# A change to a kernel

A Trainium2 kernel in raw Bass. Each change is traced through the code before it is run; then its result is given, and at the end why.

## The inputs

From the reference program:

~~~python
D_MODEL = 1024
BATCH = 1
SEQ = 512
DEPTH = 1
CHUNK = 64
N_META = 16
Q_BLOCK = 128
EPS = 1e-6
GLA_HEADS = 4
GLA_DK = 64
GLA_DV = 128
GLA_GATE_RANK = 16
GLA_TAU = 16.0
GLA_QK = GLA_HEADS * GLA_DK
GLA_VW = GLA_HEADS * GLA_DV
MLA_HEADS = 4
MLA_Q_RANK = 256
MLA_KV_RANK = 128
MLA_NOPE = 128
MLA_ROPE = 64
MLA_V = 128
MLA_OUT = MLA_HEADS * MLA_V
ROPE_BASE = 10000.0
D_MIX = GLA_VW + MLA_OUT
IN_WIDTHS = (GLA_QK, GLA_QK, GLA_VW, GLA_VW, GLA_GATE_RANK, MLA_Q_RANK, MLA_KV_RANK, MLA_ROPE)
D_IN = sum(IN_WIDTHS)
N_GROUPS = 8
EXPERTS_PER_GROUP = 8
N_EXPERTS = N_GROUPS * EXPERTS_PER_GROUP
TOP_K = 2
D_EXPERT = 512
MOE_BLOCK = 128
HG_HEADS = 8
HG_DK = 64
HG_DV = 64
HG_WIDTH = HG_HEADS * HG_DK
CONV_WIDTH = 512
CONV_K = 3
N_BRANCH = 2
PEER_HEADS = 8
PEER_NKEYS = 128
PEER_N = PEER_NKEYS * PEER_NKEYS
PEER_QDIM = 256
PEER_HALF = PEER_QDIM // 2
PEER_TOPK = 16
PEER_BLOCK = 128
IN_SPLITS = [HG_WIDTH] * 4 + [CONV_WIDTH] * 3 + [N_BRANCH * D_MODEL]
def setup_inputs(seed=0):
    out = dict(first_inputs(seed))
    for name, value in second_inputs(seed + 1).items():
        if name != "x":
            out[name + "_2"] = value
    return out
def setup_inputs(seed=0):
    import zlib
    import numpy as np
    out = dict(_drawn_inputs(seed))
    spreads = {}
    factors = {'mla_q_norm': 4.65,
     'mla_kv_norm': 3.791,
     'router_group_b': 11.61,
     'router_expert_b': 12.656,
     'hg_lb_logits_2': 4.142,
     'hg_out_norm_g_2': 12.171,
     'norm_final_g_2': 23.859,
     'gla_b_a': 3.236,
     'gla_out_norm': 6.238,
     'ffn_norm': 3.574,
     'norm_ffn_g_2': 10.805}
    for name, (base, spread) in spreads.items():
        noise = np.random.default_rng([zlib.crc32(name.encode()), seed]).standard_normal(out[name].shape)
        drawn = base * np.exp(spread * noise) if base else spread * noise
        out[name] = __import__('jax').numpy.asarray(drawn.astype(out[name].dtype))
    for name, factor in factors.items():
        out[name] = (out[name] * factor).astype(out[name].dtype)
    return out
~~~

## The kernel

This version passes the check below. Parts that the changes do not touch are left out, as marked.

~~~python
import math
from contextlib import ExitStack
import numpy as np
import concourse.bass as bass
from concourse import mybir
F32 = mybir.dt.float32
U32 = mybir.dt.uint32
I32 = mybir.dt.int32
ACT = mybir.ActivationFunctionType
ALU = mybir.AluOpType
AX = mybir.AxisListType
P = 128
D = 1024
KD = D // P
# ... lines 15 to 17 left out
NT = SEQ // P
# ... lines 19 to 21 left out
HT = SEQ // 2
FIRST, SECOND = slice(META, META + HT), slice(META + HT, L)
# ... lines 24 to 37 left out
KH = HG_W // P
PEER_H, NKEYS, TOPK = 8, 128, 16
RING = 10
# ... lines 41 to 44 left out
    at = 0
# ... lines 46 to 54 left out
        self.engine, self.sem, self.n = engine, sem, 0
# ... lines 56 to 59 left out
class Core:
# ... lines 61 to 64 left out
    def sem(self, name):
        self.sems.append(self.nc.alloc_semaphore(name=name))
        return self.sems[-1]
    def lasting(self, name):
        return self.nc.alloc_semaphore(name="lasting_" + name)
# ... lines 70 to 73 left out
    def sb(self, name, shape, dt=F32):
        return self.stack.enter_context(self.nc.sbuf_tensor("sb_" + name, shape, dt))
# ... lines 76 to 85 left out
    def sb(self, name, shape, dt=F32):
        return self.stack.enter_context(self.core.nc.sbuf_tensor(f"{self.name}_{name}", shape, dt))
    def sem(self, name):
        return self.core.sem(f"{self.name}_{name}")
# ... lines 90 to 93 left out
        self.rows = core.sb("rows", [P, KD, 512])
# ... lines 95 to 111 left out
    core.ident = core.sb("ident", [P, P])
# ... lines 113 to 115 left out
FIRST_JOBS = ("T11", "T0", "T1", "T2", "T3", "V4", "V0", "V1", "V2", "V3", "MU", "T10", "T8", "T9", "T4", "T5",
# ... lines 117 to 121 left out
def first_mixer(core, A, y):
    nc, ps, vec, ident = core.nc, core.psum, core.vec, core.ident
    PAIRS, NC, HALF = 2, SEQ // CHUNK, L // 2
# ... lines 125 to 161 left out
        p_ps, mx, ex, pn, t_ps, t_out, pv_ps, pv_out = (
            st.sem(n) for n in ("psc", "mx", "ex", "pn", "tp", "to", "pvp", "pvo"))
        w_tile, w_ready, w_used, turns = core.w.tiles, core.w.ready, core.w.summed, core.w.turns
        core.w.turns += len(FIRST_TILES) // U
        at = {name: n for n, name in enumerate(FIRST_JOBS)}
# ... lines 167 to 576 left out
                        dve.scalar_tensor_tensor(out=xn[:, k, c], in0=h[:, k, c], scalar=vec[:, VEC["mix"]][:, k:k + 1],
                                                 in1=n_rs[:, c], op0=ALU.mult, op1=ALU.mult).then_inc(xn_ready, 1)
# ... lines 579 to 683 left out
                def normalize(n):
                    dve.wait_ge(ex, n + 1)
                    step(dve.reciprocal(stat[:, 3, n:n + 1], stat[:, 2, n:n + 1]))
                    c = keys_of(n)
                    dve.tensor_scalar(prob[:, n % 3, 0:c], prob[:, n % 3, 0:c], stat[:, 3, n:n + 1], None, ALU.mult).then_inc(pn, 1)
# ... lines 689 to 694 left out
def route(core, A, y, wr, landed, gathered, T_rows, gates, block_tok, spill):
    nc, ps, ident, h = core.nc, core.psum, core.ident, core.h
    NS = SPILL + 1
# ... lines 698 to 704 left out
        rows = core.w.rows[:].rearrange("p (i b) c -> p i (b c)", b=2)
# ... lines 706 to 717 left out
        ex = st.sb("ex", [P, NS + 1])
# ... lines 719 to 724 left out
        pick, both = room(0, [2, NT, N_EXPERTS]), room(512, [NT, N_EXPERTS])
# ... lines 726 to 954 left out
def experts(core, A, wr, landed, gathered, got, work, T_rows, Y_rows, block_tok, spill):
    nc, ps, ident = core.nc, core.psum, core.ident
    F, RING, PAIRS = D_EXPERT, MOE_RING, N_EXPERTS // 2
# ... lines 958 to 970 left out
        used = [st.sem(n) for n in ("gate", "up", "down")]
# ... lines 972 to 1015 left out
        def result_out(act, u, n, wait):
            act.wait_ge(used[DOWN], n + 1)
            act.wait_ge(stored[u], wait)
            for b in range(2):
                act.activation(yo[:, u, b * 512:(b + 1) * 512], ps[:, 6 + b], ACT.Copy).then_inc(yo_ready, 1)
# ... lines 1021 to 1143 left out
    nc, ps, ident, vec, h, xn = core.nc, core.psum, core.ident, core.vec, core.h, core.y
# ... lines 1145 to 1153 left out
        (weighed, mixed, t_ps, added, squared, gains_ready, summed, plain, inv4, root4) = (
            st.sem(n) for n in ("weighed", "mixed", "tps", "added", "sq", "gains", "sum", "plain", "inv4", "root4"))
# ... lines 1156 to 1205 left out
                def add(i):
                    dve.wait_ge(t_ps, i + 1)
                    dve.tensor_tensor(tile(h, i), tile(h, i), ps[:, 2 * i:2 * i + 2].rearrange("p b (k c) -> p (b k) c", c=P),
                                      ALU.add).then_inc(added, 1)
# ... lines 1210 to 1262 left out
    conv = [A["w_in2b"][part * KH + p] for p in range(KH) for part in (1, 2, 0)]
# ... lines 1264 to 1271 left out
def second_mixer(core, A, ya1, halo):
    nc, ps, vec, ident = core.nc, core.psum, core.vec, core.ident
    NC, NL = SEQ // CHUNK, len(LEVELS) + 1
    with core.stage("mix2") as st:
# ... lines 1276 to 1286 left out
        ga = st.sb("ga", [P, KD, SEQ])
        eb, kd = ga[:, 0:KH], ga[:, KH:KD]
        F = st.sb("F", [P, 2, KH, SEQ])
        Q, K = st.sb("Q", [P, 2, KH, SEQ]), st.sb("K", [P, 2, KH, SEQ])
# ... lines 1291 to 1309 left out
        FQG, GA, CONV, GB, BR, OUT = 0, 12, 20, 32, 40, 48
# ... lines 1311 to 1314 left out
        with nc.Block() as block:
# ... lines 1316 to 1330 left out
            def _(pe):
                def product(n):
                    pe.wait_ge(w_ready[n % U], 16 * (turns + n // U + 1))
                    turn = bank_turn(n)
# ... lines 1335 to 1355 left out
                def updates():
                    pe.wait_ge(kt_out, NT)
                    pe.wait_ge(copied, 2 * KH + NT)
                    for j in range(NC - 1):
                        i, r = j // 2, slice(CHUNK * (j % 2), CHUNK * (j % 2) + CHUNK)
                        for hd in range(HG_H):
                            c = slice(HG_D * hd, HG_D * hd + HG_D)
                            o = slice(HG_D * (hd % 2), HG_D * (hd % 2) + HG_D)
                            at = (j // 2 % 2) * 256 + (hd // 2) * HG_D
                            last = nc.tensor.matmul(ps[o, 2 * (j % 2) + j // 4, at:at + HG_D], kdt[r, i, c], v[r, i, c], start=True, stop=True)
                    last.then_inc(u_ps, 1)
                def level(n, tiles=range(NT)):
# ... lines 1368 to 1372 left out
                    for i in tiles:
# ... lines 1374 to 1377 left out
                        for hd in range(HG_H):
                            r = slice(64 * (hd % 2), 64 * (hd % 2) + 64)
                            kk = K[r, n % 2, hd // 2, c] if n < NL - 1 else k[r, hd // 2, c]
# ... lines 1381 to 1384 left out
                def outputs():
                    pe.wait_ge(s_out, 2 * NL * NT)
                    for p in range(KH):
                        for i in range(NT):
                            for half in range(2):
# ... lines 1390 to 1393 left out
                                for j in (2 * i, 2 * i + 1):
                                    last = nc.tensor.matmul(ps[r, p, j * CHUNK:(j + 1) * CHUNK], state[r, p, j],
                                                            qe[r, p, j * CHUNK:(j + 1) * CHUNK], start=False, stop=j % 2 == 1,
                                                            skip_group_check=True)
                        last.then_inc(o_ps, 1)
                def sums(p):
# ... lines 1400 to 1584 left out
            def _(dve):
# ... lines 1586 to 1646 left out
                for j in range(NC - 1):
                    at = (j // 2 % 2) * 256
# ... lines 1649 to 1697 left out
                dve.sem_inc(next_inv, 1)
# ... lines 1699 to 1701 left out
QUERIES = 2 * PEER_H
# ... lines 1703 to 1722 stand in the diff
    if name == "query":
        return A["w_query"][m % QUERIES]
# ... lines 1725 to 1729 left out
def peer(core, A, late, halo, out):
    nc, ps, ident, h = core.nc, core.psum, core.ident, core.h
    hn = core.y
# ... lines 1733 to 1741 stand in the diff
        q = st.sb("q", [P, 2, HT])
        near = st.sb("near", [P, H, 2, 2 * NKEYS])
# ... lines 1744 to 1748 left out
        square = st.sb("square", [P, 2, K * K])
        cand, cand2, hit = square[:, 0], square[:, 1], square[:].rearrange("p s (a b) -> p s a b", b=K)
# ... lines 1751 to 1762 stand in the diff
        hr = core.w.rows[:].rearrange("p (i b) c -> p i (b c)", b=2)
# ... lines 1764 to 1794 stand in the diff
                def result_out(i):
                    sp.wait_ge(done, i + 1)
# ... lines 1797 to 1812 stand in the diff
                    sp.dma_start(out[NT - 1][:, 512 * c:512 * (c + 1)], res[:, 512 * c:512 * (c + 1)]).then_inc(saved, 16)
                sp.wait_ge(saved, 16 * NT + 16)
            @block.gpsimd
            def _(pool):
                for n in range(NT * PICKS):
                    g, slot = n // K, n % RING
                    i, j = tile_of(g), head_of(g) * K + n % K
# ... lines 1820 to 1826 stand in the diff
            @block.tensor
            def _(pe):
# ... lines 1829 to 1832 left out
                def query(m):
# ... lines 1834 to 1837 left out
                    if m == QUERIES:
                        pe.wait_ge(hn_ready, 1)
                    for k in range(KD):
# ... lines 1841 to 1873 stand in the diff
                                         start=k % 4 == 0, stop=False, skip_group_check=True)
# ... lines 1875 to 1914 left out
                def late_sum():
                    pe.wait_ge(added, KD)
                    pe.wait_ge(late_sq, KD)
# ... lines 1918 to 1945 stand in the diff
                            late_sum()
                        elif name == "conv":
# ... lines 1948 to 1950 left out
                        elif m < OUT:
                            branches(m - BR)
# ... lines 1953 to 1971 stand in the diff
                    n = place_of["query", 2 * r + 1]
# ... lines 1973 to 1975 left out
                    act.activation(q[:].rearrange("p s c -> p (s c)"), ps[:, 4], ACT.Copy).then_inc(q_out, 1)
# ... lines 1977 to 1983 stand in the diff
                    act.wait_ge(w_used[n % U], turns + n // U + 1)
                    if x >= 3:
                        act.wait_ge(conv_done, x // 3)
                    act.activation(conv_c, ps[:, 6, 0:HT], ACT.Copy).then_inc(conv_copied, 1)
                def gate_out(m):
                    n = place_of["late", m]
                    act.wait_ge(w_used[n % U], turns + n // U + 1)
                    act.activation(ga[:, m] if m < KD else gb[:, m - KD], ps[:, 6 + m % 2, 0:HT], ACT.Copy).then_inc(gated, 1)
                def sigmoids(n):
                    act.wait_ge(gated, KD * (n + 1))
                    t, ready = ((ga, sig_a), (gb[:], sig_b))[n]
                    act.activation(t, t, ACT.Sigmoid).then_inc(ready, 1)
# ... lines 1996 to 2022 stand in the diff
                    if i >= 1:
                        act.wait_ge(saved, 16 * i)
                    act.activation(res.rearrange("p (b c) -> p b c", b=2),
                                   ps[:, BANK[i]:BANK[i] + 2], ACT.Square, accum_out=stat[:, i, 0:1]).then_inc(squared, 1)
                    act.wait_ge(meaned, i + 1)
                    act.activation(stat[:, i, 3:4], stat[:, i, 2:3], ACT.Sqrt).then_inc(rooted, 1)
                def last_gelu(x):
# ... lines 2030 to 2042 stand in the diff
                    act.wait_ge(saved, 16 * i)
                    for c in range(2):
                        act.wait_ge(half_sum, c + 1)
                        act.activation(res[:, 512 * c:512 * (c + 1)], ps[:, BANK[i] + c], ACT.Square,
                                       accum_out=tail[:, c:c + 1]).then_inc(half_squared, 1)
# ... lines 2048 to 2090 stand in the diff
                last_squares()
            @block.vector
            def _(dve):
                step = Chain(dve, own)
                dve.tensor_tensor(hn[:, :, 0:HT], hn[:, :, 0:HT], first_rs.unsqueeze(1).to_broadcast([P, KD, HT]), ALU.mult).then_inc(scaled, 1)
# ... lines 2096 to 2107 left out
                def experts_found(g):
# ... lines 2109 to 2113 left out
                    dve.sem_inc(e_in, 1)
                def picks_found(g):
                    i, h = tile_of(g), head_of(g)
                    step(dve.tensor_copy(idf[:], idx[:]))
                    step(dve.tensor_scalar(part[:, 0], pos[:], 4, None, ALU.logical_shift_right))
                    step(dve.tensor_scalar(part[:, 1], pos[:], K - 1, None, ALU.bitwise_and))
                    step(dve.tensor_copy(pf[:], part[:]))
                    if g == 0:
                        dve.wait_ge(loaded, 32)
                    flat = hit.rearrange("p s a b -> p (s a) b")
                    step(dve.tensor_tensor(flat, pf[:].rearrange("p s k -> p (s k)").unsqueeze(2).to_broadcast([P, 2 * K, K]),
# ... lines 2125 to 2156 stand in the diff
                    dve.wait_ge(half_squared, 1)
# ... lines 2158 to 2164 left out
                    for c in range(2):
                        dve.scalar_tensor_tensor(out=res[:, 512 * c:512 * (c + 1)], in0=ps[:, BANK[i] + c],
                                                 scalar=stat[:, i, 3:4], in1=gain[:, 512 * c:512 * (c + 1)],
                                                 op0=ALU.mult, op1=ALU.mult).then_inc(done, 1)
# ... lines 2169 to 2177 stand in the diff
                    step(dve.tensor_scalar(stat[:, i, 1:2], stat[:, i, 0:1], 1.0 / D, EPS, ALU.mult, ALU.add))
                    step(dve.reciprocal(stat[:, i, 2:3], stat[:, i, 1:2]))
                    dve.sem_inc(meaned, 1)
                    dve.wait_ge(rooted, i + 1)
                    for c in range(2):
                        last = dve.scalar_tensor_tensor(out=res[:, 512 * c:512 * (c + 1)], in0=ps[:, BANK[i] + c],
                                                        scalar=stat[:, i, 3:4], in1=gain[:, 512 * c:512 * (c + 1)],
                                                        op0=ALU.mult, op1=ALU.mult)
                    step(last)
                    dve.sem_inc(done, 1)
                def convolved(p):
                    n, w = place_of["conv", 3 * p + 2], core.vec[:, VEC["conv"]]
                    dve.wait_ge(conv_copied, p + 1)
                    dve.wait_ge(w_used[n % U], turns + n // U + 1)
                    dve.tensor_copy(cc[:, 0:2], halo[:, p])
                    step(dve.tensor_tensor(cc[:, 2:], conv_c, ps[:, 7, 0:HT], ALU.mult))
                    step(dve.tensor_scalar(yb1[:, p], cc[:, 2:], w[:, 2 * KH + p:2 * KH + p + 1], None, ALU.mult))
                    for back in (1, 2):
                        tap = (2 - back) * KH + p
                        step(dve.scalar_tensor_tensor(out=yb1[:, p], in0=cc[:, 2 - back:2 - back + HT], scalar=w[:, tap:tap + 1], in1=yb1[:, p],
                                                      op0=ALU.mult, op1=ALU.add))
                    dve.tensor_tensor(yb1[:, p], yb1[:, p], ps[:, 7, HT:], ALU.mult).then_inc(conv_done, 1)
                def merge(m):
                    n = place_of["late", BR + m]
                    if m == 0:
                        dve.wait_ge(sig_a, 1)
                        dve.wait_ge(sig_b, 1)
                    dve.wait_ge(w_used[n % U], turns + n // U + 1)
                    dve.tensor_tensor(ga[:, m], ga[:, m], ps[:, 6 + m % 2, 0:HT], ALU.mult)
                    step(dve.tensor_tensor(gb[:, m], gb[:, m], ps[:, 6 + m % 2, HT:], ALU.mult))
                    dve.tensor_tensor(ga[:, m], ga[:, m], gb[:, m], ALU.add).then_inc(merged, 1)
                def add(m):
                    n = place_of["late", OUT + m]
                    dve.wait_ge(w_used[n % U], turns + n // U + 1)
                    dve.tensor_tensor(h[:, m, SECOND], h[:, m, SECOND], ps[:, 6 + m % 2, 0:HT], ALU.add).then_inc(added, 1)
                def normalize():
                    dve.wait_ge(late_ss, 1)
                    step(dve.tensor_scalar(mean, ps[:, 6, 0:HT], 1.0 / D, EPS, ALU.mult, ALU.add))
                    step(dve.reciprocal(mean, mean))
                    dve.sem_inc(late_inv, 1)
                def normalized():
# ... lines 2219 to 2223 left out
                    dve.sem_inc(hn_ready, 1)
                for g in range(2):
# ... lines 2226 to 2254 stand in the diff
        core = Core(nc, stack)
# ... lines 2256 to 2259 left out
        with core.stage("second") as st:
            late = st.sb("late", [P, 2, KH, HT])
# ... lines 2262 to 2272 left out
def constants():
# ... lines 2274 to 2293 left out
    c["reset_main"] = np.broadcast_to(starts[MAIN], (P, SEQ))
# ... lines 2295 to 2300 stand in the diff
    order = np.zeros(P, np.float32)
    for slot in range(P):
# ... lines 2303 to 2365 left out
~~~

## The check

Each version is built for the chip and then run in the instruction-level simulator with its race detector on. The run must end, and the outputs must be finite and agree with the reference within bounds. A version can fail by a data race, a semaphore race, a deadlock, NaN or inf, wrong values, a read of memory that it has not written, or a refusal by the build. The simulator fills memory that was never written with NaN and refuses most reads of bytes that still belong to an earlier tile.

## Change 1, to the kernel above

~~~diff
--- before.py
+++ after.py
@@ -1703,20 +1703,24 @@
 GA, GB, BR, OUT = (KD * n for n in range(4))
 LATE = 4 * KD
 JOBS_AT = {}
+FAN, PART = 4, 32
+BATCH = FAN
+BATCHES = NT * PEER_H * TOPK // BATCH
+PER = TOPK // BATCH
 def _jobs():
-    for g in range(10):
-        JOBS_AT.setdefault(8 * g, []).append(("query", 6 + g))
-        if g % 2:
-            JOBS_AT.setdefault(8 * g + 4, []).append(("scores", 3 + g // 2))
+    for r in range(3, PEER_H):
+        JOBS_AT.setdefault(PER * (r - 3), []).append(("query", 2 * r))
+        JOBS_AT.setdefault(PER * (r - 3) + 1, []).append(("query", 2 * r + 1))
+        JOBS_AT.setdefault(PER * (r - 3) + 2, []).append(("scores", r))
     for j in range(3 * KH + LATE):
-        JOBS_AT.setdefault(4 + 7 * j // 4, []).append(("conv", j) if j < 3 * KH else ("late", j - 3 * KH))
-    JOBS_AT.setdefault(82, []).append(("late_sum", 0))
+        JOBS_AT.setdefault(2 + 7 * j // 8, []).append(("conv", j) if j < 3 * KH else ("late", j - 3 * KH))
+    JOBS_AT.setdefault(41, []).append(("late_sum", 0))
     for h in range(PEER_H):
-        JOBS_AT.setdefault(92 + 16 * h, []).append(("query", QUERIES + 2 * h))
-        JOBS_AT.setdefault(96 + 16 * h, []).append(("query", QUERIES + 2 * h + 1))
-        JOBS_AT.setdefault(100 + 16 * h, []).append(("scores", PEER_H + h))
-    for b, job in ((90, ("rows", 2)), (94, ("rows", 3)), (98, ("residual", 2)), (128, ("residual", 3))):
-        JOBS_AT.setdefault(b, []).append(job)
+        JOBS_AT.setdefault(46 + PER * h, []).append(("query", QUERIES + 2 * h))
+        JOBS_AT.setdefault(47 + PER * h, []).append(("query", QUERIES + 2 * h + 1))
+        JOBS_AT.setdefault(48 + PER * h, []).append(("scores", PEER_H + h))
+    JOBS_AT.setdefault(52, []).append(("residual", 2))
+    JOBS_AT.setdefault(76, []).append(("residual", 3))
 _jobs()
 TILES_ORDER = [("query", m) for m in range(2, 6)] + [job for b in sorted(JOBS_AT) for job in JOBS_AT[b] if job[0] in ("query", "conv", "late")]
 def late_weights(A, name, m):
@@ -1733,9 +1737,9 @@
     xn = core.y[:, :, HT:]
     H, K = PEER_H, TOPK
     LOW = -3.0e38
-    PICKS, BATCH, GROUPS = H * K, 2, 2 * NT * PEER_H // 2
-    BATCHES, PER = NT * PICKS // BATCH, K // BATCH
-    DIAGS = 4
+    PICKS, GROUPS = H * K, NT * PEER_H
+    TILE = PICKS // BATCH
+    BLOCKS = 4
     with core.stage("peer") as st:
         ring = st.sb("ring", [P, RING, 2 * D])
         keys = st.sb("keys", [P, 2 * H, NKEYS])
@@ -1751,12 +1755,13 @@
         top, pos = st.sb("top", [P, K]), st.sb("pos", [P, K], U32)
         part, pf = st.sb("part", [P, 2, K], U32), st.sb("pf", [P, 2, K])
         found = st.sb("found", [P, 2, K])
-        which = st.sb("which", [P, K])
         ex, sums = st.sb("ex", [P, 2, K]), st.sb("sums", [P, GROUPS, 2])
+        own_pick = st.sb("own_pick", [P, 2, 2, K])
         pick = st.sb("pick", [P, NT, PICKS], U32)
         gate, dots = st.sb("gate", [P, NT, PICKS]), st.sb("dots", [P, NT, PICKS])
-        acts, mix = st.sb("acts", [P, DIAGS, BATCH]), st.sb("mix", [P, DIAGS, BATCH])
-        diag = st.sb("diag", [P, DIAGS, BATCH, P])
+        acts, mix = st.sb("acts", [P, BLOCKS, BATCH]), st.sb("mix", [P, BLOCKS, BATCH])
+        block_of = st.sb("block", [P, BLOCKS, BATCH, PART])
+        spread = st.sb("spread", [P, PART])
         stat = st.sb("stat", [P, NT, 4])
         cc, conv_c = gb[:, 0:2].rearrange("p k c -> p (k c)")[:, 0:2 + HT], gb[:, 2]
         conv_copied, conv_done = st.sem("convc"), st.sem("convd")
@@ -1764,31 +1769,39 @@
         gain = gb[:, 0:KD // 2].rearrange("p k c -> p (k c)")
         res = late[:, 0].rearrange("p k c -> p (k c)")
         ya1, yb1 = late[:, 0], late[:, 1]
-        ga = hr[:, 2:4].rearrange("p i (k c) -> p (i k) c", c=HT)
+        ga = h[:, :, FIRST]
         sqn = gb
         mean, rs = ya1[:, 0], ya1[:, 1]
         place_of = {job: n for n, job in enumerate(TILES_ORDER)}
         first_keys, first_q, first_rs, _ = first_search(core)
         scaled = st.sem("scaled")
-        BANK = (0, 2, 6, 0)
+        BANK = (0, 2, 0, 2)
+        ROW_BANKS = ((0, 1, 2, 3, 6, 7), (4,), (6, 7), (6, 7))
         (loaded, own, q_out, s_ps, s_out, r_ps, r_out, picked, e_in, e_out, dotted, gelued, mixed, diagonal, spent,
          squared, meaned, rooted, done, saved, gain_in, gated, sig_a, sig_b, merged, added, late_sq, late_ss, late_inv,
          late_root, hn_ready) = (
             st.sem(n) for n in ("ld", "own", "qo", "sp", "so", "rp", "ro", "pick", "ei", "eo", "dot", "gelu", "mix",
                                 "diag", "spent", "sq", "mean", "root", "done", "saved", "gain", "gated", "sga", "sgb", "merged", "added", "lsq", "lss", "linv",
             "lroot", "hn"))
+        which_ready, gate_ready, turned, taken = (st.sem(n) for n in ("which", "gatev", "turned", "taken"))
         landed = [st.sem(f"row{n}") for n in range(RING)]
         half_sum, half_squared = st.sem("hsum"), st.sem("hsq")
         tail = st.sb("tail", [P, 4])
         LAST = BATCHES - 1
+        SQUARES_AT = (47, 2 * TILE + 2, 3 * TILE + 2)
         w_ready, w_used, turns = core.w.ready, core.w.summed, core.w.turns
         def tile_of(g):
-            return 2 * (g // (2 * H)) + g % 2
+            return g // H
         def head_of(g):
-            return g % (2 * H) // 2
+            return g % H
         def place(b):
             g = b // PER
             return tile_of(g), head_of(g) * K + b % PER * BATCH
+        SCORED = [("scores", r) for r in range(3)]
+        for b in range(BATCHES):
+            SCORED += [job for job in JOBS_AT.get(b, ()) if job[0] == "scores"]
+        def turns_before(b):
+            return min(GROUPS, 2 + max(0, (b + PER - 3) // PER))
         with nc.Block() as block:
             @block.sync
             def _(sp):
@@ -1797,16 +1810,17 @@
                     sp.dma_start(out[i], res).then_inc(saved, 16)
                 sp.dma_start(keys[:], A["keys"]).then_inc(loaded, 16)
                 sp.dma_start(io[:], A["iota16"]).then_inc(loaded, 16)
+                sp.dma_start(spread[:], A["spread"]).then_inc(loaded, 16)
                 for n, (name, m) in enumerate(TILES_ORDER):
                     if n >= U:
                         if (name, m) == ("query", QUERIES):
                             sp.wait_ge(hn_ready, 1)
                             sp.dma_start(gain, A["final2_rows"]).then_inc(gain_in, 16)
-                        if (name, m) == ("query", QUERIES + 10):
+                        if (name, m) == ("query", QUERIES + 8):
                             result_out(0)
-                            result_out(1)
                         sp.wait_ge(w_used[n % U], turns + n // U)
                         sp.dma_start(core.w.tiles[:, n % U], late_weights(A, name, m)).then_inc(w_ready[n % U], 16)
+                result_out(1)
                 result_out(2)
                 for c in range(2):
                     sp.wait_ge(done, NT + c)
@@ -1820,7 +1834,7 @@
                     if n % K == 0:
                         pool.wait_ge(picked, g + 1)
                     if n >= RING:
-                        pool.wait_ge(spent, n - RING + 1)
+                        pool.wait_ge(spent, (n - RING) // BATCH + 1)
                     pool.indirect_dma_start(out=ring[:, slot], out_offset=None, in_=A["peer_uv"],
                                             in_offset=bass.IndirectOffsetOnAxis(ap=pick[:, i, j:j + 1], axis=0)
                                             ).then_inc(landed[slot], 16)
@@ -1841,33 +1855,55 @@
                         last = nc.tensor.matmul(ps[:, 4, side * HT:(side + 1) * HT], core.w.tiles[:, u, k],
                                                 hn[:, k, half * HT:(half + 1) * HT], start=k == 0, stop=k == KD - 1)
                     last.then_inc(w_used[u], 1)
-                def scores(r):
+                def scores(r, taken_before):
                     if r == 1:
-                        pe.wait_ge(loaded, 32)
+                        pe.wait_ge(loaded, 48)
                     if r >= 1:
                         pe.wait_ge(q_out, r)
                         pe.wait_ge(s_out, r)
+                    if taken_before:
+                        pe.wait_ge(taken, taken_before)
                     for s in range(2):
                         for i in range(2):
                             qs, ks = (q[:, s], keys[:, 2 * (r % H) + s]) if r else (first_q[:, s], first_keys[:, s])
                             last = nc.tensor.matmul(ps[:, 5, (2 * s + i) * P:(2 * s + i + 1) * P], qs[:, i * P:(i + 1) * P],
                                                     ks, start=True, stop=True)
                     last.then_inc(s_ps, 1)
-                def rows(i, bank):
+                def turn(g, scored, parts=(0, 1)):
+                    if 0 in parts:
+                        pe.wait_ge(s_out, scored)
+                        if g >= 1:
+                            pe.wait_ge(taken, 2 * g)
+                        pe.wait_ge(which_ready, g + 1)
+                    if 1 in parts:
+                        pe.wait_ge(gate_ready, g + 1)
+                    n0, n1 = parts[0], parts[-1] + 1
+                    for a in range(FAN):
+                        for kk in range(FAN):
+                            o = ps[PART * kk:PART * kk + PART, 5, 0:2 * K].rearrange("p (s c a) -> p s c a", s=2, a=FAN)
+                            src = own_pick[:, g % 2].rearrange("p s (c k) -> p s c k", k=FAN)
+                            last = nc.tensor.matmul(o[:, n0:n1, :, a], ident[:, PART * a:PART * a + PART], src[:, n0:n1, :, kk],
+                                                    start=True, stop=True)
+                    last.then_inc(turned, 2 - len(parts) + (len(parts) - 1) * 2)
+                def rows(i, step):
+                    banks = ROW_BANKS[i]
+                    if i >= 2 and step == 0:
+                        pe.wait_ge(hn_ready, 1)
+                        pe.wait_ge(late_inv, 1)
+                    if step >= len(banks):
+                        pe.wait_ge(r_out, 8 * i + step - len(banks) + 1)
+                    a, c = step // 2, step % 2
+                    bank = banks[step % len(banks)]
+                    for k in range(4 * c, 4 * c + 4):
+                        src = hn[:, k, i * P + PART * a:i * P + PART * (a + 1)]
+                        for kk in range(FAN):
+                            last = nc.tensor.matmul(ps[PART * kk:PART * (kk + 1), bank, (k % 4) * P:(k % 4 + 1) * P], src, ident[:],
+                                                    start=True, stop=True)
+                    last.then_inc(r_ps, 1)
+                def residual(i):
                     if i >= 2:
                         pe.wait_ge(hn_ready, 1)
-                        pe.wait_ge(late_inv, 1)
-                    if i == 3:
-                        pe.wait_ge(r_out, 6)
-                    for k in range(KD):
-                        last = nc.tensor.transpose(ps[:, bank + k // 4, (k % 4) * P:(k % 4 + 1) * P],
-                                                   hn[:, k, i * P:(i + 1) * P], ident[:])
-                    last.then_inc(r_ps, 1)
-                def residual(i):
-                    if i == 2:
-                        pe.wait_ge(r_out, 8)
-                    if i == 3:
-                        pe.wait_ge(done, 1)
+                        pe.wait_ge(done, i - 1)
                     for k in range(KD):
                         nc.tensor.matmul(ps[:, BANK[i] + k // 4, (k % 4) * P:(k % 4 + 1) * P],
                                          h[:, k, META + i * P:META + (i + 1) * P], ident[:],
@@ -1918,28 +1954,62 @@
                     for m in range(KD):
                         last = nc.tensor.matmul(ps[:, 6, 0:HT], core.ones[:], sqn[:, m], start=m == 0, stop=m == KD - 1)
                     last.then_inc(late_ss, 1)
-                scores(0)
+                def mixing(b):
+                    i, j = place(b)
+                    pe.wait_ge(diagonal, BATCH * (b + 1))
+                    for c in range(2):
+                        for a in range(FAN):
+                            slot = (b * BATCH + a) % RING
+                            last = nc.tensor.matmul(ps[PART * a:PART * a + PART, BANK[i] + c], block_of[:, b % BLOCKS, a],
+                                                    ring[:, slot, D + 512 * c:D + 512 * (c + 1)],
+                                                    start=False, stop=j + BATCH == PICKS, skip_group_check=True)
+                    last.then_inc(spent, 1)
+                def last_mixing():
+                    i = NT - 1
+                    for a in range(FAN):
+                        pe.wait_ge(diagonal, BATCH * LAST + a + 1)
+                        slot = (LAST * BATCH + a) % RING
+                        for c in range(2):
+                            last = nc.tensor.matmul(ps[PART * a:PART * a + PART, BANK[i] + c], block_of[:, LAST % BLOCKS, a],
+                                                    ring[:, slot, D + 512 * c:D + 512 * (c + 1)],
+                                                    start=False, stop=True, skip_group_check=True)
+                            if a == FAN - 1:
+                                last.then_inc(half_sum, 1)
+                scores(0, 0)
                 pe.wait_ge(scaled, 1)
-                rows(0, 0)
-                rows(1, 2)
+                for step in range(6):
+                    rows(0, step)
                 query(2)
+                turn(0, 1, (0,))
+                turn(0, 1, (1,))
                 query(3)
-                pe.wait_ge(r_out, 4)
+                for step in range(6, 8):
+                    rows(0, step)
+                pe.wait_ge(r_out, 8)
                 residual(0)
                 residual(1)
-                scores(1)
+                turn(1, 1)
+                scores(1, 4)
                 query(4)
                 query(5)
-                scores(2)
+                scores(2, 4)
+                scored = 3
                 for b in range(BATCHES):
-                    i, j = place(b)
+                    if b % PER == 3 and b // PER + 2 < GROUPS:
+                        turn(b // PER + 2, scored)
+                    i = b // TILE
+                    if b % TILE == TILE - 1 and i + 1 < NT:
+                        for step in range(3):
+                            rows(i + 1, step)
+                    if b % TILE == 0 and i >= 1:
+                        for step in range(3, 8):
+                            rows(i, step)
                     for name, m in JOBS_AT.get(b, ()):
                         if name == "query":
                             query(m)
                         elif name == "scores":
-                            scores(m)
-                        elif name == "rows":
-                            rows(m, 6)
+                            scores(m, 2 * turns_before(b))
+                            scored += 1
                         elif name == "residual":
                             residual(m)
                         elif name == "late_sum":
@@ -1953,19 +2023,8 @@
                         else:
                             result(m - OUT)
                     if b < LAST:
-                        pe.wait_ge(diagonal, BATCH * (b + 1))
-                    for x in range(BATCH):
-                        if b == LAST:
-                            pe.wait_ge(diagonal, BATCH * b + x + 1)
-                        slot = (b * BATCH + x) % RING
-                        end = j + x == PICKS - 1
-                        for c in range(2):
-                            last = nc.tensor.matmul(ps[:, BANK[i] + c], diag[:, b % DIAGS, x], ring[:, slot, D + 512 * c:D + 512 * (c + 1)],
-                                                    start=False, stop=end, skip_group_check=True)
-                            if b == LAST and x == BATCH - 1:
-                                last.then_inc(half_sum, 1)
-                        if b < LAST:
-                            last.then_inc(spent, 1)
+                        mixing(b)
+                last_mixing()
             @block.scalar
             def _(act):
                 def query_out(r):
@@ -1977,7 +2036,7 @@
                 def scores_out(r):
                     act.wait_ge(s_ps, r + 1)
                     if r >= H:
-                        act.wait_ge(picked, 2 * (r - H) + 2)
+                        act.wait_ge(picked, r + 1)
                     act.activation(near[:, r % H].rearrange("p s c -> p (s c)"), ps[:, 5], ACT.Copy).then_inc(s_out, 1)
                 def conv_out(x):
                     n = place_of["conv", x]
@@ -1996,27 +2055,32 @@
                 def late_square(m):
                     act.wait_ge(added, m + 1)
                     act.activation(sqn[:, m], h[:, m, SECOND], ACT.Square).then_inc(late_sq, 1)
-                def rows_out(i, bank):
-                    act.wait_ge(r_ps, i + 1)
-                    for c in range(2):
-                        act.activation(hr[:, i, 512 * c:512 * (c + 1)], ps[:, bank + c], ACT.Copy).then_inc(r_out, 1)
+                def rows_out(i, step):
+                    a, c = step // 2, step % 2
+                    if i >= 1:
+                        act.wait_ge(dotted, PICKS * i - FAN + a + 1)
+                    act.wait_ge(r_ps, 8 * i + step + 1)
+                    bank = ROW_BANKS[i][step % len(ROW_BANKS[i])]
+                    act.activation(hr[:, a, 512 * c:512 * (c + 1)], ps[:, bank], ACT.Copy).then_inc(r_out, 1)
                 def exponentials(g):
                     act.wait_ge(e_in, g + 1)
                     act.activation(ex[:, g % 2], ex[:, g % 2], ACT.Exp, accum_out=sums[:, g, 0:1]).then_inc(e_out, 1)
                 def gelu(b):
                     i, j = place(b)
                     act.wait_ge(dotted, BATCH * (b + 1))
-                    if b >= DIAGS:
-                        act.wait_ge(mixed, b - DIAGS + 1)
-                    act.activation(acts[:, b % DIAGS], dots[:, i, j:j + BATCH], ACT.Gelu).then_inc(gelued, 1)
+                    if b >= BLOCKS:
+                        act.wait_ge(mixed, b - BLOCKS + 1)
+                    act.activation(acts[:, b % BLOCKS], dots[:, i, j:j + BATCH], ACT.Gelu).then_inc(gelued, 1)
                 def diagonals(b):
                     act.wait_ge(mixed, b + 1)
-                    if b >= DIAGS:
-                        act.wait_ge(spent, BATCH * (b - DIAGS + 1))
+                    if b == 0:
+                        act.wait_ge(loaded, 48)
+                    if b >= BLOCKS:
+                        act.wait_ge(spent, b - BLOCKS + 1)
                     for x in range(BATCH):
-                        act.activation(diag[:, b % DIAGS, x], ident[:], ACT.Copy, scale=mix[:, b % DIAGS, x:x + 1]).then_inc(diagonal, 1)
+                        act.activation(block_of[:, b % BLOCKS, x], spread[:], ACT.Copy, scale=mix[:, b % BLOCKS, x:x + 1]).then_inc(diagonal, 1)
                 def squares(i):
-                    act.wait_ge(spent, PICKS * (2 * (i // 2) + 2) - (K if i % 2 == 0 else 0))
+                    act.wait_ge(spent, TILE * (i + 1))
                     if i == 0:
                         act.wait_ge(hn_ready, 1)
                         act.wait_ge(gain_in, 16)
@@ -2030,13 +2094,13 @@
                     i, j = place(LAST)
                     act.wait_ge(dotted, BATCH * LAST + x + 1)
                     if x == 0:
-                        act.wait_ge(mixed, LAST - DIAGS + 1)
-                    act.activation(acts[:, LAST % DIAGS, x:x + 1], dots[:, i, j + x:j + x + 1], ACT.Gelu).then_inc(gelued, 1)
+                        act.wait_ge(mixed, LAST - BLOCKS + 1)
+                    act.activation(acts[:, LAST % BLOCKS, x:x + 1], dots[:, i, j + x:j + x + 1], ACT.Gelu).then_inc(gelued, 1)
                 def last_diagonal(x):
                     act.wait_ge(mixed, LAST + x + 1)
                     if x == 0:
-                        act.wait_ge(spent, BATCH * (LAST - DIAGS + 1))
-                    act.activation(diag[:, LAST % DIAGS, x], ident[:], ACT.Copy, scale=mix[:, LAST % DIAGS, x:x + 1]).then_inc(diagonal, 1)
+                        act.wait_ge(spent, LAST - BLOCKS + 1)
+                    act.activation(block_of[:, LAST % BLOCKS, x], spread[:], ACT.Copy, scale=mix[:, LAST % BLOCKS, x:x + 1]).then_inc(diagonal, 1)
                 def last_squares():
                     i = NT - 1
                     act.activation(stat[:, i, 3:4], stat[:, 0, 2:3], ACT.Sqrt)
@@ -2048,43 +2112,49 @@
                     act.wait_ge(meaned, i + 1)
                     act.activation(stat[:, i, 3:4], stat[:, i, 2:3], ACT.Sqrt).then_inc(rooted, 1)
                 scores_out(0)
-                rows_out(0, 0)
-                rows_out(1, 2)
+                for step in range(6):
+                    rows_out(0, step)
                 exponentials(0)
                 query_out(1)
+                for step in range(6, 8):
+                    rows_out(0, step)
                 exponentials(1)
                 scores_out(1)
                 query_out(2)
                 scores_out(2)
                 for b in range(BATCHES):
-                    g, at = b // PER, b % PER
+                    g, at, i = b // PER, b % PER, b // TILE
                     if b >= 1:
                         diagonals(b - 1)
-                    if b < LAST:
-                        gelu(b)
-                    for name, m in JOBS_AT.get(b - 2, ()):
+                    for name, m in JOBS_AT.get(b - 1, ()):
                         if name == "query" and m % 2 == 1:
                             query_out(m // 2)
                         elif name == "scores":
                             scores_out(m)
-                        elif name == "rows":
-                            rows_out(m, 6)
                         elif name == "conv" and m % 3 == 0:
                             conv_out(m)
                         elif name == "late" and m < BR:
                             gate_out(m)
                             if m % KD == KD - 1:
                                 sigmoids(m // KD)
-                    for name, m in JOBS_AT.get(b - 4, ()):
+                    if b % TILE == TILE - 1 and i + 1 < NT:
+                        for step in range(3):
+                            rows_out(i + 1, step)
+                    if b % TILE == 0 and i >= 1:
+                        for step in range(3, 8):
+                            rows_out(i, step)
+                    if b < LAST:
+                        gelu(b)
+                    for name, m in JOBS_AT.get(b - 2, ()):
                         if name == "late" and m >= OUT:
                             late_square(m - OUT)
                         elif name == "late_sum":
                             act.wait_ge(late_inv, 1)
                             act.activation(rs, mean, ACT.Sqrt).then_inc(late_root, 1)
-                    if at == PER // 2 and g + 2 < GROUPS:
+                    if at == 2 and g + 2 < GROUPS:
                         exponentials(g + 2)
-                    if g in (15, 16, 31) and at == 2:
-                        squares({15: 0, 16: 1, 31: 2}[g])
+                    if b in SQUARES_AT:
+                        squares(SQUARES_AT.index(b))
                 for x in range(BATCH):
                     last_gelu(x)
                     last_diagonal(x)
@@ -2125,32 +2195,53 @@
                                            io[:].unsqueeze(1).to_broadcast([P, 2 * K, K]), ALU.is_equal))
                     step(dve.tensor_tensor(hit, hit, idf[:].unsqueeze(2).to_broadcast([P, 2, K, K]), ALU.mult))
                     step(dve.tensor_reduce(found[:].rearrange("p s k -> p (s k)"), flat, AX.X, ALU.add))
-                    step(dve.scalar_tensor_tensor(out=which[:], in0=found[:, 0], scalar=float(NKEYS), in1=found[:, 1],
-                                                  op0=ALU.mult, op1=ALU.add))
-                    dve.tensor_copy(pick[:, i, h * K:(h + 1) * K], which[:]).then_inc(picked, 1)
+                    if g >= 2:
+                        dve.wait_ge(turned, 2 * (g - 1))
+                    dve.scalar_tensor_tensor(out=own_pick[:, g % 2, 0], in0=found[:, 0], scalar=float(NKEYS), in1=found[:, 1],
+                                             op0=ALU.mult, op1=ALU.add).then_inc(which_ready, 1)
                     dve.wait_ge(e_out, g + 1)
                     step(dve.reciprocal(sums[:, g, 1:2], sums[:, g, 0:1]))
-                    step(dve.tensor_scalar(gate[:, i, h * K:(h + 1) * K], ex[:, g % 2], sums[:, g, 1:2], None, ALU.mult))
+                    dve.tensor_scalar(own_pick[:, g % 2, 1], ex[:, g % 2], sums[:, g, 1:2], None, ALU.mult).then_inc(gate_ready, 1)
+                def picks_taken(g):
+                    i, h = tile_of(g), head_of(g)
+                    dve.wait_ge(turned, 2 * g + 1 if g == 0 else 2 * g + 2)
+                    dve.tensor_copy(pick[:, i, h * K:(h + 1) * K], ps[:, 5, 0:K]).then_inc(picked, 1)
+                    dve.sem_inc(taken, 1)
+                def gates_taken(g):
+                    i, h = tile_of(g), head_of(g)
+                    dve.wait_ge(turned, 2 * g + 2)
+                    dve.tensor_copy(gate[:, i, h * K:(h + 1) * K], ps[:, 5, K:2 * K]).then_inc(taken, 1)
                 def products(b):
                     i, j = place(b)
-                    if b % PER == 0:
-                        dve.wait_ge(r_out, 2 * i + 2)
                     for x in range(BATCH):
                         n = b * BATCH + x
                         if b == LAST and x == 0:
                             mixing(b - 1)
+                        if b % TILE == 0:
+                            dve.wait_ge(r_out, 8 * i + 2 * x + 2)
                         dve.wait_ge(landed[n % RING], 16 * (n // RING + 1))
-                        dve.tensor_tensor_reduce(ring[:, n % RING, 0:D], ring[:, n % RING, 0:D], hr[:, i], 1.0, 0.0, ALU.mult, ALU.add,
+                        dve.tensor_tensor_reduce(ring[:, n % RING, 0:D], ring[:, n % RING, 0:D], hr[:, x], 1.0, 0.0, ALU.mult, ALU.add,
                                                  dots[:, i, j + x:j + x + 1]).then_inc(dotted, 1)
                         if b == LAST:
                             last_mixing(x)
                         elif x == 0 and b >= 1:
                             mixing(b - 1)
+                            evictions(b - 1)
+                def evictions(b):
+                    for name, m in JOBS_AT.get(b, ()):
+                        if name == "conv" and m % 3 == 2:
+                            convolved(m // 3)
+                        elif name == "late" and BR <= m < OUT:
+                            merge(m - BR)
+                        elif name == "late" and m >= OUT:
+                            add(m - OUT)
+                        elif name == "late_sum":
+                            normalize()
                 def last_mixing(x):
                     i, j = place(LAST)
                     dve.wait_ge(gelued, LAST + x + 1)
-                    dve.wait_ge(diagonal, BATCH * (LAST - DIAGS + 1))
-                    dve.tensor_tensor(mix[:, LAST % DIAGS, x:x + 1], acts[:, LAST % DIAGS, x:x + 1], gate[:, i, j + x:j + x + 1],
+                    dve.wait_ge(diagonal, BATCH * (LAST - BLOCKS + 1))
+                    dve.tensor_tensor(mix[:, LAST % BLOCKS, x:x + 1], acts[:, LAST % BLOCKS, x:x + 1], gate[:, i, j + x:j + x + 1],
                                       ALU.mult).then_inc(mixed, 1)
                 def last_finish():
                     i = NT - 1
@@ -2169,9 +2260,11 @@
                 def mixing(b):
                     i, j = place(b)
                     dve.wait_ge(gelued, b + 1)
-                    if b >= DIAGS:
-                        dve.wait_ge(diagonal, BATCH * (b - DIAGS + 1))
-                    dve.tensor_tensor(mix[:, b % DIAGS], acts[:, b % DIAGS], gate[:, i, j:j + BATCH],
+                    if b % PER == 0:
+                        dve.wait_ge(taken, 2 * (b // PER) + 2)
+                    if b >= BLOCKS:
+                        dve.wait_ge(diagonal, BATCH * (b - BLOCKS + 1))
+                    dve.tensor_tensor(mix[:, b % BLOCKS], acts[:, b % BLOCKS], gate[:, i, j:j + BATCH],
                                       ALU.mult).then_inc(mixed, 1)
                 def finish(i):
                     dve.wait_ge(squared, i + 1)
@@ -2226,29 +2319,25 @@
                     keys_found(g)
                     experts_found(g)
                     picks_found(g)
+                    picks_taken(g)
+                    gates_taken(g)
                 for b in range(BATCHES):
                     g, at = b // PER, b % PER
                     products(b)
                     if g + 2 < GROUPS:
-                        if at == 1:
+                        if at == 0:
                             keys_found(g + 2)
-                        elif at == 3:
+                        elif at == 1:
                             experts_found(g + 2)
-                        elif at == 5:
+                        elif at == 2:
                             picks_found(g + 2)
-                    for name, m in JOBS_AT.get(b - 2, ()):
-                        if name == "conv" and m % 3 == 2:
-                            convolved(m // 3)
-                        elif name == "late" and BR <= m < OUT:
-                            merge(m - BR)
-                        elif name == "late" and m >= OUT:
-                            add(m - OUT)
-                        elif name == "late_sum":
-                            normalize()
-                    if ("late_sum", 0) in JOBS_AT.get(b - 5, ()):
+                        else:
+                            picks_taken(g + 2)
+                            gates_taken(g + 2)
+                    if ("late_sum", 0) in JOBS_AT.get(b - 2, ()):
                         normalized()
-                    if g in (15, 16, 31) and at == 3:
-                        finish({15: 0, 16: 1, 31: 2}[g])
+                    if b - 1 in SQUARES_AT:
+                        finish(SQUARES_AT.index(b - 1))
                 last_finish()
 def program(nc, A, out):
     with ExitStack() as stack:
@@ -2295,6 +2384,7 @@
     masks = [(s // (2 * m) == t // (2 * m)) & (s % (2 * m) < m) & (t % (2 * m) >= m) for m in LEVELS] + [s == t]
     c["level_masks"] = np.stack(masks, axis=1).astype(np.uint32)
     c["head_pairs"] = (s // HG_D == t // HG_D).astype(np.float32)
+    c["spread"] = (s % PART == np.arange(PART)[None, :]).astype(np.float32)
     c["iota16"] = np.broadcast_to(np.arange(TOPK, dtype=np.float32), (P, TOPK))
     c["before"] = (s < t).astype(np.float32)
     c["iota128"] = np.broadcast_to(np.arange(P, dtype=np.float32), (P, P))
~~~

### Trace

1. The hunks, in order.
- Jobs: FAN=4, PART=32, BATCH=4, BATCHES=128, PER=4; query, scores, conv and late jobs are rescheduled.
- Peer buffers: `diag` becomes `block_of` [P,4,4,32]; `spread` and `own_pick` are new; `which` goes.
- Names: `ga` moves to `h[:, :, FIRST]`; BANK becomes (0,2,0,2); ROW_BANKS and the semaphores which_ready, gate_ready, turned and taken are new.
- Order: `tile_of(g)` becomes `g // H` and `head_of(g)` becomes `g % H`.
- SP loads `spread`; Pool waits on `spent` per batch.
- PE: `scores` takes `taken_before`; `turn`, stepped `rows`, quadrant `mixing` and a new prologue are added.
- ACT: stepped `rows_out`, a changed `near` reuse wait, `block_of` writes and a new prologue.
- DVE: `own_pick`, `picks_taken`, `gates_taken`, `evictions` and a new loop.
- Constants: `spread`.

2. Space and operands. `diag` held 4·2·128·4 = 4096 B per partition; `block_of` holds 4·4·32·4 = 2048 B, `spread` 128 B, `own_pick` 256 B, and `which` frees 64 B. The sum shrinks. A `turn` matmul has a [128,32] stationary operand and an output starting at partition 32·kk, one of the quadrant starts. `spread` is written by SP and read after `act.wait_ge(loaded, 48)`, which covers all three loads of 16. Nothing here refuses the build from the printed lines.

3. Counts of `turned`. `2 - len(parts) + (len(parts) - 1) * 2` gives 1 for one part and 2 for both. Group 0 adds 1+1; each later group adds 2. `gates_taken(g)` waits for 2g+2, which matches. `taken` gains one from `dve.sem_inc(taken, 1)` and one from the gate copy, so 2g+2 is reached after group g. The sem_inc is not attached to the pick copy, but the gate copy follows on the Vector queue, which is strict FIFO, and carries its own increment. The counts agree.

4. Ring reuse: row n waits `spent >= (n-10)//4+1`. At n=10 that is 1, and batch 0 covers rows 0 to 3; slot 0 held row 0, so it is free. At n=14, slot 4 held row 4 of batch 1, and the wait is 2. At n=511 row 501 is in batch 125, and the wait is 126. `last.then_inc(spent, 1)` closes each batch before the last, so slot reuse closes.

5. What does the new group order ask of the scores? Previously g=1 was tile 1, head 0: `2*(1//16)+1%2 = 1`, `1%16//2 = 0`. Now g=1 is tile 0, head 1. `scores(r)` uses `keys[:, 2 * (r % H) + s]`, and `scores_out(r)` writes `near[:, r % H]`, so r names the head within a half of the tokens. Scores 0 holds head 0 for both tiles of the first half. Head 1 is produced only by `scores(1, ...)`, from the q made by queries 2 and 3. Thus group 1 now needs scores 1; before, it needed only scores 0.

The new wait `act.wait_ge(picked, r + 1)` confirms the tile-major reading: r=8 overwrites head 0, whose last reader is group 8, tile 1.

6. Prologue on PE, in order: `scores(0, 0)`, rows steps 0 to 5, `query(2)`, the two parts of `turn(0, ...)`, `query(3)`, rows steps 6 and 7, the residuals, `turn(1, 1)`, then `scores(1, 4)`. `turn(1, 1)` executes `pe.wait_ge(which_ready, 2)` and `pe.wait_ge(gate_ready, 2)`. Those are incremented by the Vector engine in `picks_found(1)`, after `keys_found(1)` and `experts_found(1)`. Group 1 needs head 1, which PE issues only after `turn(1, 1)`. Even if PE got past it, `scores(1, 4)` waits for `taken >= 4`, which group 1 itself must supply.

7. The same circle on ACT: `exponentials(1)` comes before `scores_out(1)`. `exponentials(1)` waits `e_in >= 2`, incremented by `experts_found(1)`, while `near[:, 1]` is filled only by `scores_out(1)`, later on the same queue. So two engines each put the producer behind the consumer. The body of `keys_found` is left out, so its wait cannot be quoted. If it waits for the scores of the head it reads, nothing can move. If it still counts group pairs, it reads `near[:, 1]` before any write. Either way group 1 cannot be right.

8. Is the steady loop affected too? DVE at b=0 runs `keys_found(2)`, head 2, and `scores(2, 4)` is in the prologue. At b=4 `keys_found(3)` needs scores 3, placed at b=2. Those orders fit; only the prologue was left on the old order.

9. The split turn of group 0. Part 0 gives turned=1, on which `picks_taken(0)` reads `ps[:, 5, 0:K]`. Part 1 waits only for `gate_ready >= 1`, incremented before that read, and writes columns 16 to 31 of bank 5 on all quadrants. Nothing orders the two. The Trainium skill's PSUM page says a TensorE write and a VectorE read in one bank and quadrant collide even at disjoint columns. This is a possible bank conflict earlier in time, dependent on how the detector treats disjoint columns.

10. Remaining places. The last batch increments `half_sum` after each of its two banks, and ACT reads bank 2 while PE writes bank 3, which are different banks. Row step 6 of tile 0 waits `r_out >= 1` and reuses bank 0 after its copy; `residual(0)` follows `r_out >= 8`.

11. Weighing. The circle in steps 6 and 7 holds on every schedule if the omitted score wait is per head, as the rewritten order suggests. The forecast is a stall in the prologue: PE at `turn(1, 1)`, ACT at `exponentials(1)`, DVE waiting for scores 1. The alternatives are an unwritten read of `near[:, 1]` and the bank conflict.

Verdict before the run: it deadlocks (chance of passing: 5 in 100).

### Result

The version failed with a semaphore race.

~~~text
SemaphoreRace: DVE (I-14989) waits for semaphore $112 peer_ld >= 32, which can be met by SP (I-8010) (incremented it to 16), SP (I-8011) (incremented it to 32) and also by SP (I-8011) (incremented it to 32), SP (I-8012) (incremented it to 48): on hardware the wait may pass after either.
~~~

## Trying a fix

The Vector wait is `dve.wait_ge(loaded, 32)` in `picks_found(0)`. SP issues three DMAs that each add 16 to `loaded`: keys (likely I-8010), io (likely I-8011) and the new spread (likely I-8012). Any two give 32, so io may not have landed. The added spread DMA set this off; PE and ACT already wait for 48. The Vector wait must count all three, without delaying any load.

Two printed faults lie behind it. Steps 6 and 7 hold: group 1 is now head 1, yet `turn(1, 1)` and `exponentials(1)` precede `scores(1, 4)` and `scores_out(1)`. The producers must come first, with `taken` 2 and `s_out` 2. Step 9 holds as well: `picks_taken(0)` reads bank 5 at `turned` 1 while part 1 may write it, so it needs 2.

~~~diff
--- before.py
+++ after.py
@@ -1989,6 +1989,6 @@
                 residual(0)
                 residual(1)
-                turn(1, 1)
-                scores(1, 4)
+                scores(1, 2)
+                turn(1, 2)
                 query(4)
                 query(5)
@@ -2119,6 +2119,6 @@
                 for step in range(6, 8):
                     rows_out(0, step)
+                scores_out(1)
                 exponentials(1)
-                scores_out(1)
                 query_out(2)
                 scores_out(2)
@@ -2190,5 +2190,5 @@
                     step(dve.tensor_copy(pf[:], part[:]))
                     if g == 0:
-                        dve.wait_ge(loaded, 32)
+                        dve.wait_ge(loaded, 48)
                     flat = hit.rearrange("p s a b -> p (s a) b")
                     step(dve.tensor_tensor(flat, pf[:].rearrange("p s k -> p (s k)").unsqueeze(2).to_broadcast([P, 2 * K, K]),
@@ -2205,5 +2205,5 @@
                 def picks_taken(g):
                     i, h = tile_of(g), head_of(g)
-                    dve.wait_ge(turned, 2 * g + 1 if g == 0 else 2 * g + 2)
+                    dve.wait_ge(turned, 2 * g + 2)
                     dve.tensor_copy(pick[:, i, h * K:(h + 1) * K], ps[:, 5, 0:K]).then_inc(picked, 1)
                     dve.sem_inc(taken, 1)
~~~

At 48 all three loads have landed, so no pair can stand in for another. `scores(1, 2)` needs only group 0's two `taken` increments, and `turn(1, 2)` then waits until bank 5 is copied, so the prologue closes without a circle. The main risk is the left-out body of `keys_found`: if its score wait still follows the paired group order, a later group may read `near` too early. Buffers and totals stay as they are. Chance of passing: 62 in 100.

The patched version deadlocked.

~~~text
DeadlockException: Deadlock detected!
simulate(): machine quiescent with 39 timeline(s) still parked — deadlock:
  core 0 I-12408: parked on DeviceAcquire { device: Engine { engine: PE, component: WAIT_STAGE }, role: OTHER, parts: DeviceParts { mask: 65535, mode: 0 } }
  core 0 I-12408: parked on SemWait { wait: SyncWait { sync_type: semaphore, id: 125, ant_name: Some("peer_diag"), wait_mode: sem_ge_imm, wait_value: Some(268), wait_reg: None }, receive_overhead_ns: 29 }
  core 0 I-12409: parked on DeviceAcquire { device: Engine { engine: PE, component: WAIT_STAGE }, role: OTHER, parts: DeviceParts { mask: 65535, mode: 0 } }
  core 0 I-12410: parked on DeviceAcquire { device: Engine { engine: PE, component: WAIT_STAGE }, role: OTHER, parts: DeviceParts { mask: 65535, mode: 0 } }
[cut]
~~~

### A second try, on top of the first

The first try's faults are gone: the run is past `loaded` and the prologue. A fault they hid shows now. The printed PE line, cut after three instructions, waits for `peer_diag` >= 268 = 4·(66+1): `mixing(66)`. `diagonals(66)` stands in ACT's pass 67, but ACT's pass 66 ends in `squares(1)`, since `SQUARES_AT` holds 2·32+2. That waits for `meaned` >= 2 from `finish(1)`. DVE runs it in pass 67, after `picks_taken(18)`, as 67 % 4 is 3. This needs `turn(18)`, which PE reaches in pass 67, after `mixing(66)`. So the circle closes.

Entry 98 repeats it with `picks_taken(26)`; 47 is safe, for `finish(0)` falls in pass 48. The change's `SQUARES_AT` is at fault. Passes 67 and 99 put `diagonals` before the squares and the finishes in passes 68 and 100, with no turn awaited in those two passes.

~~~diff
--- before.py
+++ after.py
@@ -1789,5 +1789,5 @@
         tail = st.sb("tail", [P, 4])
         LAST = BATCHES - 1
-        SQUARES_AT = (47, 2 * TILE + 2, 3 * TILE + 2)
+        SQUARES_AT = (47, 2 * TILE + 3, 3 * TILE + 3)
         w_ready, w_used, turns = core.w.ready, core.w.summed, core.w.turns
         def tile_of(g):
~~~

In pass 67 ACT issues `diagonals(66)` and `gelu(67)` before the squares, so PE reaches `turn(18)` and DVE reaches `finish(1)` in pass 68. The rows of batch 68 need `spent` 67 at most, which `mixing(66)` supplies. Pass 99 works alike, and `residual(3)` at 76 still follows `done` 2. No count or buffer changes. What remains is a fault later than the stall, in the last tile or in the values. Chance of passing: 82 in 100.

The patched version passed the check.

The run confirms the patch set as a whole, in the check and not on a chip. It cures the load race and the stall at `squares(1)`. The prologue reorder and the `turned` wait were not tested alone; calling the prologue a fault rested on the left-out body of `keys_found`. The `turned` wait gives up group 0's overlap of the pick copy with part 1; part 0 of that turn may still run before the gates are ready. No further place to mend shows.

## Why change 1 failed

The deciding rule, in the message and on the Trainium skill's DMA page, is that an intermediate count of a semaphore shared by DMAs in flight does not say which transfer landed. In the passing kernel only `keys` and `io` were counted there, so the old total meant that both had ended. The DMA page measured such stale reads on trn2, so a chip could be harmed: an incomplete `io` gives wrong one-hot hits and wrong expert picks. That harm was not run.

The second fault falls under another rule. Each queue runs in order, so a wait that closes a circle through work placed later on another queue never ends. Before the change no `picks_taken` stood before `finish` on the Vector queue, so `finish` did not depend on a later PE turn. Moving the squares one pass later puts `diagonals(66)` before `squares(1)` on ACT, so `mixing(66)` and then `turn(18)` can run, and the circle is broken.

The trace in hindsight. Step 2 stopped short. It closed the new load on ACT's wait, "which covers all three loads of 16", and did not look at the other waiters. The kernel listing prints `dve.wait_ge(loaded, 32)` in `picks_found`, a few lines above the hunk that edits that function, and no hunk of the change touches it.

Step 8 looked only at the scores and concluded that "only the prologue was left on the old order". Following `SQUARES_AT` through passes 66 and 67 of ACT, DVE and PE would have found the second fault, which the first patched run reported. Step 11 left the load race out of both its forecast and its alternatives, so its verdict named the wrong first failure.

The circle in steps 6 and 7 was never run as a failure. The Vector wait on the loads belongs to group 0, ahead of the place where that stall would come, and the first try reordered the prologue before it could show. It stays likely and not shown, since the waits in `keys_found` are left out.

Step 9's bank-5 overlap was not run as a failure either. The patched version removes it by making the pick copy wait for both parts of the turn.

To carry over. When a change adds a DMA to a semaphore that other loads in flight already share, list every wait on that semaphore on every engine, unchanged lines included. When it adds a cross-engine wait to a loop, walk each queue around it and on into the next pass, since a later line on the same queue may be what the other engine waits for.
